# A change to a kernel

A Trainium2 kernel in raw Bass. Each change is traced through the code before it is run; then its result is given, and at the end why.

## The inputs

From the reference program:

~~~python
D_MODEL = 1024
BATCH = 1
SEQ = 1024
DEPTH = 1
N_MEM = 256
D_FF = 2816
D_POOL = 512
POOL_WINDOWS = (2, 4, 8, 16)
N_POOL_GROUPS = len(POOL_WINDOWS)
POOL_GROUP = D_POOL // N_POOL_GROUPS
D_SSM = 256
SSM_GROUP = 16
N_SSM_GROUPS = D_SSM // SSM_GROUP
SSM_STATE = 64
N_XHEADS = 4
XHEAD_DIM = D_MODEL // N_XHEADS
D_IN = D_POOL + D_SSM + 2 * D_MODEL
EPS = 1e-6
kernel_name = "hybrid_pool_s5_gated_encoder_layer"
~~~

The reference program's inputs, by name, type and shape:

~~~text
x: float32 [1, 1024, 1024]
mem: float32 [1, 256, 1024]
ffn1_norm: float32 [1, 1024]
ffn1_w_gate: float32 [1, 1024, 2816]
ffn1_w_up: float32 [1, 1024, 2816]
ffn1_w_down: float32 [1, 2816, 1024]
mix_norm: float32 [1, 1024]
w_in: float32 [1, 1024, 2816]
pool_w: float32 [1, 4, 128, 128]
pool_scale: float32 [1, 512]
w_pool_proj: float32 [1, 512, 1024]
ssm_a_re: float32 [1, 2, 16, 64]
ssm_a_im: float32 [1, 2, 16, 64]
ssm_log_dt: float32 [1, 2, 16]
ssm_b_re: float32 [1, 2, 16, 64, 16]
ssm_b_im: float32 [1, 2, 16, 64, 16]
ssm_c_re: float32 [1, 2, 16, 16, 64]
ssm_c_im: float32 [1, 2, 16, 16, 64]
ssm_d: float32 [1, 256]
w_glu_val: float32 [1, 256, 1024]
w_glu_gate: float32 [1, 256, 1024]
w_mix_out: float32 [1, 1024, 1024]
xattn_norm: float32 [1, 1024]
mem_norm: float32 [1, 1024]
w_q: float32 [1, 1024, 1024]
w_kv: float32 [1, 1024, 2048]
w_xo: float32 [1, 1024, 1024]
ffn2_norm: float32 [1, 1024]
ffn2_w_gate: float32 [1, 1024, 2816]
ffn2_w_up: float32 [1, 1024, 2816]
ffn2_w_down: float32 [1, 2816, 1024]
final_norm: float32 [1024]
~~~

## The kernel

This version passes the check below. Parts that the changes do not touch are left out, as marked.

~~~python
import numpy as np
import concourse.bass as bass
from concourse import mybir
from contextlib import ExitStack
F32 = mybir.dt.float32
F32R = mybir.dt.float32r
ALU = mybir.AluOpType
ACT = mybir.ActivationFunctionType
AX = mybir.AxisListType.X
P = 128
D = 1024
L = 1024
KT = D // P
HALF = 512
F_FF = 2816
FT = F_FF // P
N_MEM = 256
HEADS = 4
HD = D // HEADS
WINDOWS = (2, 4, 8, 16)
PAD = max(WINDOWS) // 2
G = 16
HG = 16
S = 64
T = P // HG
NC = L // T
PAIRS = G // 2
COLS = 2 * PAIRS
DIAGS = 2 * T - 1
EPS = 1e-6
RING = 6
KV_BUFFER = (0, 1, 2, 3, 0, 1, 2, 3, 0, 1, 2, 4, 0, 1, 2, 4)
# ... lines 33 to 38 stand in the diff
TWO_PI_HI = 6.28125
TWO_PI_LO = float(np.float32(2 * np.pi - 6.28125))
PI_IN = 3.1415925
GU_ORDER = ("w11", "w12", "s2", "s1", "w22", "s3", "s4")
GU_FIRST = ("s1", "s2", "s3", "w22", "w11", "w12", "s4")
GU_X = {"w11": ("b", 0), "w12": ("b", 1), "s4": ("b", 2), "s1": ("t", 0), "s3": ("t", 1), "w22": ("t", 2), "s2": ("t", 3)}
GU_N = 7 * FT
COPIES_FIRST, ADDS_FIRST, ADDS = 2, 9, 7
def combined_first(f, n):
    return f == 1 and n == 0
TURN_AT = ((5, 0), (5, 2), (5, 4), (5, 6), (7, 0), (7, 2), (7, 4), (7, 6))
KERN_AT = ((11, 0), (11, 1), (15, 0), (15, 1))
TURN_OUT = tuple((n + (i + 2) // 7, (i + 2) % 7) for n, i in TURN_AT)
DN = (((0,), 0, (((0, 1), 1), ((1, 1), 1)), 2),
      ((2, 3, 1), 1, (((1, 0), 1), ((1, 1), -1)), 0),
      ((2, 0, -1), 3, (((1, 1), 1),), 1),
      ((0, 3, 1), 2, (((0, 0), 1), ((1, 1), 1)), 3),
      ((3,), 0, (((0, 0), 1), ((1, 0), 1)), 4),
# ... lines 57 to 60 left out
DN_N = len(DN) * FP
# ... lines 62 to 82 left out
class Tally:
    def __init__(self, sem):
        self.sem, self.n = sem, 0
# ... lines 86 to 90 left out
class Pass:
    def __init__(self, kind, key, halves, raw):
        self.kind, self.key, self.halves, self.raw = kind, key, halves, raw
        self.landed, self.load_after, self.after, self.part = [], 0, [], 0
        self.high = self.sum = 0
        self.low = self.release = None
def stage_units():
    kv = [("v", k) for k in range(KT)] + [("k", m) for m in range(KT)]
    mix = [("w_in", 4), ("w_in", 5)] + [("w_in", m) for m in range(4)] + [("w_in", 6 + m) for m in range(KT)]
    mix += [("pool_proj", j) for j in range(KT // 2)]
    for j in range(KT // 2):
        mix += [("w_in", 14 + 2 * j), ("w_in", 15 + 2 * j)] + ([("glu", j)] if j < LATE_GLU else [])
    mix += [("glu", j) for j in range(LATE_GLU, KT // 2)]
    mix += [("mix_out", m) for m in range(KT)]
    att = [("w_q", m) for m in range(KT)] + [("w_xo", m) for m in range(KT)]
    return kv, mix + att
def weight_plan():
    ops, holder = [], [None] * RING
    landed, last_read = [0] * 8, [[None, None] for _ in range(4)]
    lows = {"pool": 0, "dve": 0}
    at = units = unit_hi = high = sums = 0
    def take(kind, key, count, raw, low_by="pool"):
        nonlocal at
        at += at % count
        op = Pass(kind, key, [(at + k) % RING for k in range(count)], raw)
        at += count
        op.after = [holder[h].release for h in op.halves if holder[h]]
        for h in op.halves:
            holder[h] = op
        lows[low_by] += 1
        op.low = low_by, lows[low_by]
        ops.append(op)
        return op
    def arrive(raw, loads):
        after = sorted({x for r in raw for x in last_read[r] if x})
        for r in raw:
            landed[r] += 16 * loads
        return after, [(r, landed[r]) for r in raw]
# ... lines 129 to 137 stand in the diff
        last_read[op.raw[0]] = [op.low, op.low]
    def ffn(f):
        nonlocal high, sums
        for n in range(FT):
            raw = [2 * ((n + 1 - f) % 2), 2 * ((n + 1 - f) % 2) + 1]
            after, where = arrive(raw, 1)
            order = GU_FIRST if combined_first(f, n) else GU_ORDER
            for i, name in enumerate(order):
                op = take("gu", (f, n, i, name), 1, raw)
                op.load_after, op.landed = after, where
                high += 1
                op.high, op.release = high, ("gstep", GU_N * f + 7 * n + i + 1)
                if name[0] == "s":
                    op.sum = sums + {"s1": 1, "s2": 2, "s3": 3, "s4": 5 if combined_first(f, n) else 4}[name]
            sums += 5 if combined_first(f, n) else 4
            for r in raw:
                last_read[r] = [op.low, op.low]
        first = 2 * (1 - f)
        for s, (w, *_) in enumerate(DN):
            for kp in range(FP):
                r = (first + (kp // 2 if s == 0 else (FP + 1) // 2 + (s - 1) * FP + kp)) % 4
                part = kp % 2 if s == 0 else 0
                after, where = arrive_part(r, part) if s == 0 else arrive([r], len(w[:2]))
                op = take("dn", (f, s, kp), 1, [r], "dve" if len(w) > 1 else "pool")
                op.load_after, op.landed, op.part = after, where, part
                high += 1
                op.high = high
                if len(w) > 1:
                    sums += 1
                    op.sum = sums
                op.release = (("dbank", DN_BANKS * f + MP * (s + 1)) if kp == FP - 1 else
                              ("dstep", DN_STEPS * f + (FP - 1) * s + kp + 1))
                if s == 0:
                    last_read[r][part] = op.low
                else:
# ... lines 173 to 180 stand in the diff
    ctx = ExitStack()
    with ctx:
        def sem(name):
            return ctx.enter_context(nc.semaphore(name))
        def tensors(where, specs):
            return [where.enter_context(nc.sbuf_tensor(n, s, d)) for n, s, d in specs]
        w_hi, w_lo, raw = tensors(ctx, [("w_hi", [P, RING, KP, P], F32R), ("w_lo", [P, RING, KP, P], F32R),
                                        ("raw", [P, 2, D], F32)])
        acc = tensors(ctx, [("acc", [P, L], F32)])[0]
        with ExitStack() as v:
            diag_hi, diag_lo = tensors(v, [("diag_hi", [P, L], F32R), ("diag_lo", [P, L], F32R)])
        sq, rn = tensors(ctx, [("sq", [P, L], F32), ("rn", [P, L], F32)])
        gains, ones, ident = tensors(ctx, [("gains", [P, 6, KT], F32), ("ones", [P, P], F32), ("ident", [P, P], F32)])
        ones_r, norm_hi, nidx, turn8 = tensors(ctx, [("ones_r", [P, P], F32R), ("norm_hi", [P, L // P], F32R),
                                                     ("nidx", [P, NC], F32), ("turn8", [P, COLS], F32)])
        pscale, m8, dskip, edge, eye = tensors(ctx, [
            ("pscale", [P, 4], F32), ("m8", [P, COLS], F32), ("dskip", [2 * HG, PAIRS], F32),
# ... lines 198 to 218 left out
        with ExitStack() as v:
            merged, mixed_hi, mixed_lo = tensors(v, [
                ("merged", [P, KT, L], F32), ("mixed_hi", [P, 4, L], F32R), ("mixed_lo", [P, 4, L], F32R)])
# ... lines 222 to 259 left out
        s_w_used, s_gstep, s_dstep, s_dbank = (sem(n) for n in ("w_used", "gu_op_done", "dn_step_done", "dn_bank_done"))
        released = {"used": s_w_used, "gstep": s_gstep, "dstep": s_dstep, "dbank": s_dbank}
        raw_landed = [sem(f"raw_landed{i}") for i in range(4)] + [sem(f"raw_second_landed{i}") for i in range(4)]
        s_w_hi, s_w_high, s_w_sum = (sem(n) for n in ("unit_hi_written", "block_hi_written", "w_blocks_summed"))
        s_w_low = {"pool": sem("w_lo_written_by_pool"), "dve": sem("w_lo_written_by_dve")}
        s_prod, s_free = sem("product_done"), sem("psum_pair_free")
        s_dve = sem("dve_step")
        s_d2a, s_a2d, s_d2p = sem("dve_for_act"), sem("act_for_dve"), sem("dve_for_pe")
        s_const, s_late, s_mem, s_pl, s_plc = (sem(n) for n in
            ("first_const_loaded", "const_loaded", "mem_loaded", "pl_loaded", "pl_c_loaded"))
        s_x, s_q, s_norm = [sem(f"x_loaded{m}") for m in range(KT)], sem("q_split"), sem("squares_summed")
        s_estore, s_tabst, s_fstore, s_kstore, s_mstore = (sem(n) for n in
            ("e_stored", "tab_stored", "f_stored", "k_stored", "m_stored"))
        s_kvraw, s_kvused = [sem(f"kv_w_loaded{b}") for b in range(5)], sem("kv_w_used")
        s_vhi, s_vlo, s_vstore, s_khi, s_klo, s_keyst, s_lastst = (sem(n) for n in
            ("v_hi_written", "v_lo_written", "v_stored", "keys_hi_written", "keys_lo_written", "keys_stored",
             "last_keys_stored"))
        s_msq, s_total, s_fac, s_fsp, s_mg, s_mn, s_xn = (sem(n) for n in
            ("mem_squared", "squares_totalled", "norm_on_diagonals", "first_norm_spread", "mem_scaled", "mem_normed",
             "x_normed"))
        s_pd, s_pa, s_den = sem("ssm_angles_ready"), sem("ssm_functions_done"), sem("ssm_denominators_done")
        s_small, s_kept, s_gains = sem("ssm_small_step"), sem("ssm_small_kept"), sem("gains_loaded")
        s_ee, s_turned, s_eout = sem("e_written"), sem("e_turned"), sem("e_copied")
        s_ca, s_kern, s_kout, s_kfinal = (sem(n) for n in
            ("f_written", "kernels_done", "kernels_copied", "kernels_final"))
        s_rot, s_trig = sem("rotation_ready"), sem("rotation_functions_done")
        s_hspill, s_hload, s_pw, s_sst, s_uld = (sem(n) for n in
            ("h_spilled", "h_reloaded", "pool_w_loaded", "s_stored", "u_loaded"))
        s_step = [sem("ssm_step_loaded0"), sem("ssm_step_loaded1")]
        s_yst, s_yld = [sem("y_stored0"), sem("y_stored1")], sem("y_loaded")
        s_k_in, s_v_in = [sem("k_loaded0"), sem("k_loaded1")], [sem("v_loaded0"), sem("v_loaded1")]
        s_final, s_out = sem("out_half_final"), sem("out_stored")
        s_scaled, s_rows, s_pfinal = sem("gain_applied"), sem("factors_copied"), sem("out_half_final_by_pool")
        s_prob, s_mixed = sem("probabilities_normalised"), sem("mixed_hi_written")
        s_tile, s_xf, s_xd, s_xt_hi, s_xt_lo, s_xb_hi, s_xb_lo, s_sq, s_sqadd = (sem(n) for n in
            ("x_tile_final", "x_scaled", "x_blocks_summed", "t_hi_written", "t_lo_written", "b_hi_written",
             "b_lo_written", "squared", "squares_added"))
        s_diag, s_spread, s_rn = sem("diag_written"), sem("norm_spread"), sem("norm_kept")
        s_gcopy, s_gadd, s_gate, s_silu, s_act, s_actst, s_act_g, s_gstore = (sem(n) for n in
            ("gu_bank_copied", "gu_bank_added", "gate_scaled", "silu_written", "act_written", "act_stored",
             "act_in_gate_written", "act_in_gate_stored"))
        s_acts = [[sem(f"acts_loaded{b}_{c}") for c in range(len(ACT_CHUNKS))] for b in range(4)]
        s_xre, s_a_hi, s_a_lo, s_dev = (sem(n) for n in ("x_reloaded", "act_hi_written", "act_lo_written", "dn_bank_added"))
        s_bgo, s_bhi, s_bsq, s_badd = (sem(n) for n in ("h_tiles_final", "next_hi_written", "h_squared", "h_squares_added"))
        block = ctx.enter_context(nc.Block())
        sums = ps[3]
        finished = {}
# ... lines 307 to 312 stand in the diff
            return ffn_ops[f][GU_N + d]
        def unit_views(op):
            h = op.halves[0]
            return [w[:, h:h + 2].rearrange("p r k c -> p (r k) c") for w in (w_hi, w_lo)]
        def raw_half(r):
            return raw[:, r] if r < 2 else raw2[:, r - 2]
        def raw_block(op, b):
            return raw_half(op.raw[b // 2])[:, (b % 2) * HALF:(b % 2 + 1) * HALF]
        def raw_part(op, k):
            return raw_half(op.raw[0])[:, (op.part + k) * HALF:(op.part + k + 1) * HALF]
        def block_of(op):
            f, n, _, name = op.key
            if not combined_first(f, n):
                return {"w11": 0, "w12": 1, "w22": 3, "s1": 2, "s2": 0, "s3": 2, "s4": 1}[name]
            return {"w11": 0, "w12": 1, "w22": 3, "s1": 2, "s2": 2, "s3": 2, "s4": 2}[name]
        def act_home(s, kp):
            if kp == FP - 1:
# ... lines 330 to 339 left out
        def acts_arrived(f, s, kp):
# ... lines 341 to 344 left out
            return s_acts[homes[s]][c], 16 * (f * homes.count(homes[s]) + homes[:s + 1].count(homes[s]))
        def pair_at(k):
            return ps[(k + sum(k >= finished["pairs", f] for f in range(2) if ("pairs", f) in finished)) % 4]
        def ffn_bank(f, *use):
            r = BANK_AT[f][use] % 8
            return ps[(finished["pairs", f] + f + r // 2) % 4][:, r % 2]
# ... lines 351 to 385 left out
        KEPT_AT, KV_ROOM = 5 * L, 2 * L
# ... lines 387 to 397 left out
        def kv_home(u):
            return (raw[:, 0], raw[:, 1], acc[:], start_room[:, KV_ROOM:KV_ROOM + D], sq[:])[KV_BUFFER[u]]
# ... lines 400 to 413 left out
        def _(pe):
            used, prod = Tally(s_w_used), Tally(s_prod)
            free, ready = Tally(s_free), Tally(s_d2p)
            owed = [0]
            passes = iter(plan)
# ... lines 419 to 430 left out
            def wait_low(op):
                by, count = op.low
                pe.wait_ge(s_w_low[by], count)
            def take_unit():
                op = next(passes)
                assert op.kind == "unit"
                wait_low(op)
                return unit_views(op)
# ... lines 439 to 444 left out
            def wait_dve():
                pe.wait_ge(s_d2p, ready.add())
# ... lines 447 to 465 left out
            def opening(xhi, xlo, order=None):
# ... lines 467 to 469 left out
                unit_product(xhi, xlo, each=lambda: sum_squares(L, ahead=1) if next(tile) == KT // 2 else None)
# ... lines 471 to 487 left out
            def ffn(f):
                finished["pairs", f] = prod.n
# ... lines 490 to 522 left out
                def gu_pass(op, bank, kp):
                    side, x = GU_X[op.key[3]]
# ... lines 525 to 535 left out
                first = [next(passes) for _ in range(7)]
                def first_pass(op, kp):
                    if kp == 0:
                        wait_bank("gu", 0, op.key[2])
                        wait_low(op)
                    gu_pass(op, ffn_bank(f, "gu", 0, op.key[2]), kp)
# ... lines 542 to 564 left out
                for n in range(1, FT):
                    for i, name in enumerate(GU_ORDER):
                        op = next(passes)
# ... lines 568 to 601 left out
                for d in range(apart):
                    op = next(passes)
# ... lines 604 to 609 left out
                if f:
                    ops = [next(passes) for _ in range(LAST_STEPS)]
# ... lines 612 to 718 left out
            def pool_mix(g):
# ... lines 720 to 723 left out
                finished["pool mix", g] = prod.n
# ... lines 725 to 736 left out
            def ssm_out(q):
                pair = take_pair()
                _, f_m, m_m, _ = step_sets[q % 2]
# ... lines 740 to 770 left out
                ssm_out(q)
            for j in range(EARLY_GATES, KT // 2):
                pool_proj()
            def glu(j):
                if j == 0:
                    wait_dve()
                whi, wlo = take_unit()
                for m2 in range(2):
                    for gv in range(2):
                        product(whi, wlo, y_hi, y_lo, 2, t0=4 * m2 + 2 * gv)
                        finished["glu value" if gv else "glu gate", 2 * j + m2] = prod.n
                owed[0] += 1
            for j in range(KT // 2):
                unit_product(ua_hi, ua_lo)
                unit_product(ua_hi, ua_lo)
                if j < LATE_GLU:
                    glu(j)
            for j in range(LATE_GLU, KT // 2):
# ... lines 789 to 794 stand in the diff
                if c == 0:
                    pe.wait_ge(s_q, 2 * (hd + 1))
                    pe.wait_ge(s_k_in[hd % 2], 32 * (hd // 2 + 1))
                for t in range(4):
                    cols = slice(c * HALF + t * P, c * HALF + (t + 1) * P)
                    out = pair[:, t // 2, (t % 2) * N_MEM:(t % 2 + 1) * N_MEM]
                    for d in range(2):
                        qh, ql = ua_hi[:, 2 * hd + d, cols], ua_lo[:, 2 * hd + d, cols]
                        mm(out, qh, k_hi[:, hd % 2, d], d == 0, False)
                        mm(out, qh, k_lo[:, hd % 2, d], False, False)
                        mm(out, ql, k_hi[:, hd % 2, d], False, d == 1, done=(d == 1 and t == 3))
                finished["scores", j] = prod.n
            def turn(j):
                pair = take_pair()
                pe.wait_ge(s_prob, j + 1)
                for t in range(4):
                    for mt in range(2):
                        ins = nc.tensor.transpose(pair[:, mt, t * P:(t + 1) * P],
# ... lines 813 to 815 left out
                finished["turn", j] = prod.n
            def attend(j):
# ... lines 818 to 829 left out
                finished["attend", j] = prod.n
# ... lines 831 to 847 left out
            def heads_ready():
                k = next(tile)
                if k == 0:
                    pe.wait_ge(s_free, finished["attend", 2 * HEADS - 3])
# ... lines 852 to 856 left out
            finished["w_xo"] = prod.n
# ... lines 858 to 860 left out
            assert next(passes, None) is None
        @block.sync
        def _(sp):
# ... lines 864 to 871 left out
            def act_load(f, s, c):
                k0, k1 = ACT_CHUNKS[c]
                t, k = act_home(s, k0)
                arrived, _ = acts_arrived(f, s, k0)
# ... lines 876 to 886 left out
            def room(op):
                for by, count in op.load_after:
                    sp.wait_ge(s_w_low[by], count)
# ... lines 890 to 920 left out
            for op in plan:
                if op.kind == "unit":
                    room(op)
                    sp.dma_start(raw_half(op.raw[0]), a["weights"][op.key]).then_inc(raw_landed[op.raw[0]], 16)
                elif op.kind == "gu":
                    f, n, i, _ = op.key
                    if i:
                        continue
                    if n == 1:
# ... lines 930 to 939 left out
                        else:
                            sp.wait_ge(s_prod, finished["w_xo"])
# ... lines 942 to 952 left out
                    for q, r in enumerate(op.raw):
                        sp.dma_start(raw_half(r), a[f"gu{f + 1}"][n, :, 2 * q:2 * q + 2, :].rearrange("p b x -> p (b x)")
                                     ).then_inc(raw_landed[r], 16)
                else:
                    f, s, kp = op.key
                    before_down(f, s * FP + kp)
                    room(op)
                    for k, b in enumerate(DN[s][0][:2]):
                        sp.dma_start(raw_part(op, k), a[f"dn{f + 1}"][b, kp]).then_inc(raw_landed[op.landed[0][0]], 16)
# ... lines 962 to 964 left out
                sp.dma_start(a["out"][m, :, HALF:L], h[:, m, HALF:L]).then_inc(s_out, 16)
            for k, m in enumerate(POOL_SECOND):
                sp.wait_ge(s_pfinal, k + 1)
                sp.dma_start(a["out"][m, :, HALF:L], h[:, m, HALF:L]).then_inc(s_out, 16)
            for k, m in enumerate(m for m in range(KT) if m not in POOL_FIRST):
                sp.wait_ge(s_final, len(second) + k + 1)
                sp.dma_start(a["out"][m, :, 0:HALF], h[:, m, 0:HALF]).then_inc(s_out, 16)
            sp.wait_ge(s_out, 16 * 2 * KT)
        @block.gpsimd
        def _(pool):
            add = nc.gpsimd.tensor_tensor
            def landed(op, k=None):
                for r, count in op.landed if k is None else op.landed[k:k + 1]:
                    pool.wait_ge(raw_landed[r], count)
            def low(op, src):
                h = op.halves[0]
                hi, lo = (w[:, h].rearrange("p k c -> p (k c)") for w in (w_hi, w_lo))
# ... lines 982 to 987 stand in the diff
                for name, count in op.after:
                    pool.wait_ge(released[name], count)
                if op.key == late_unit:
                    pool.wait_ge(s_prob, 2 * HEADS)
                nc.gpsimd.tensor_scalar(hi, src, 1.0, 0.0, ALU.mult, ALU.add).then_inc(s_w_hi, 1)
                pool.wait_ge(s_w_hi, op.high)
                add(lo, src, hi.bitcast(F32), op=ALU.subtract).then_inc(s_w_low["pool"], 1)
            def product(ops):
                by = {op.key[3]: op for op in ops}
                b = [raw_block(ops[0], k) for k in range(4)]
                n_sum = by["s1"].sum
                def total(out, x, y, op=ALU.add):
                    add(out, x, y, op=op).then_inc(s_w_sum, 1)
                def lower(name):
                    low(by[name], b[block_of(by[name])])
                late = ops[0].key[:2] == (1, 1)
                if late:
                    landed(ops[0])
                    lower("w11")
                landed(ops[0], 1)
                total(b[2], b[2], b[3])
                landed(ops[0], 0)
                if combined_first(*ops[0].key[:2]):
                    lower("s1")
                    pool.wait_ge(s_w_low["pool"], by["s1"].low[1])
                    total(b[2], b[2], b[0])
                    lower("s2")
                    pool.wait_ge(s_w_low["pool"], by["s2"].low[1])
                    pool.wait_ge(s_w_sum, n_sum + 1)
                    total(b[2], b[2], b[3], ALU.subtract)
                    lower("s3")
                    lower("w22")
                    pool.wait_ge(s_w_low["pool"], by["w22"].low[1])
# ... lines 1021 to 1028 left out
                else:
                    if not late:
                        lower("w11")
                    pool.wait_ge(s_w_low["pool"], by["w11"].low[1])
# ... lines 1033 to 1037 left out
                    pool.wait_ge(s_w_low["pool"], by["s1"].low[1])
                    pool.wait_ge(s_w_sum, n_sum + 1)
                    total(b[2], b[0], b[3], ALU.subtract)
                    pool.wait_ge(s_w_low["pool"], by["w12"].low[1])
# ... lines 1042 to 1045 left out
            def down(ops):
                def total(op):
                    w = DN[op.key[1]][0]
                    if len(w) > 1:
                        landed(op)
                        add(raw_part(op, 0), raw_part(op, 0), raw_part(op, 1),
                            op=ALU.add if w[2] > 0 else ALU.subtract).then_inc(s_w_sum, 1)
                for op in ops:
                    total(op)
                    if len(DN[op.key[1]][0]) == 1:
                        low(op, raw_part(op, 0))
            small = Tally(s_small)
            def link(ins, tally=small):
                tally.add()
                ins.then_inc(tally.sem, 1)
                pool.wait_ge(tally.sem, tally.at())
# ... lines 1062 to 1099 left out
            for out, x, y, op in (("qr", "t1", "t2", ALU.add), ("qi", "t2", "t1", ALU.subtract)):
# ... lines 1101 to 1105 left out
            for k, x, y, op in ((0, 0, 1, ALU.subtract), (1, 1, 0, ALU.add)):
# ... lines 1107 to 1113 left out
            late_unit = stage_units()[1].index(("w_xo", 2))
            stream = iter(plan)
            for op in stream:
                if op.kind == "unit":
                    unit(op)
                elif op.kind == "gu":
                    product([op] + [next(stream) for _ in range(6)])
                else:
                    down([op] + [next(stream) for _ in range(DN_N - 1)])
# ... lines 1123 to 1129 left out
        def _(act):
# ... lines 1131 to 1144 left out
            def finished_product(*name):
                act.wait_ge(s_prod, finished[name])
                return pair_at(finished[name] - 1)
# ... lines 1148 to 1154 left out
            k_c, k_s, _ = kept(start_room[:, KEPT_AT:KEPT_AT + L])
# ... lines 1156 to 1172 left out
            def block_high(op):
                if op.sum:
                    act.wait_ge(s_w_sum, op.sum)
                else:
                    for r, count in op.landed:
                        act.wait_ge(raw_landed[r], count)
                for name, count in op.after:
                    act.wait_ge(released[name], count)
                src = raw_block(op, block_of(op)) if op.kind == "gu" else raw_part(op, 0)
                nc.scalar.activation(w_hi[:, op.halves[0]].rearrange("p k c -> p (k c)"), src, ACT.Copy).then_inc(s_w_high, 1)
            def ffn(f, gi, weights_at, beside=lambda n, i: None, next_hi=None):
# ... lines 1184 to 1189 left out
                def splits(key):
                    for op in ops[weights_at.get(key, slice(0, 0))]:
                        block_high(op)
                def opening_raw():
                    for k in range(KP):
                        for j in range(2):
# ... lines 1196 to 1199 left out
                            nc.scalar.activation(X[j][:], h[:, m], ACT.Copy, scale=gain(m)).then_inc(s_xf, 1)
                            splits(("tile", m))
                        for j in range(2):
                            act.wait_ge(s_xd, 4 * (KP * f + k) + 2 * j + 2)
                            nc.scalar.activation(xt_hi[:, 2 * j:2 * j + 2, k], two(X[j]), ACT.Copy).then_inc(s_xt_hi, 1)
# ... lines 1205 to 1220 left out
                def block(k, b):
                    m, at = 2 * k + (b > 0), slice(HALF, L) if b == 2 else slice(0, HALF)
                    nc.scalar.activation(xb_hi[:, b, k], h[:, m, at], ACT.Copy, scale=gain(m)).then_inc(s_xb_hi, 1)
                def keys_high(j):
                    act.wait_ge(s_kvused, KT + 2 * j + 2)
                    nc.scalar.activation(k_out(j)[0], key_bank(j), ACT.Copy).then_inc(s_khi, 1)
                def values_high(t):
                    act.wait_ge(s_kvused, KT)
                    act.wait_ge(s_total, 2)
                    nc.scalar.activation(v_out(t)[0], ps[t][:], ACT.Copy, scale=mem_rows[:, t:t + 1]).then_inc(s_vhi, 1)
                def b_high(k):
                    act.wait_ge(s_xn, 2 * k + 2)
                    nc.scalar.activation(xb_hi[:, 0, k], h[:, 2 * k, 0:HALF], ACT.Copy).then_inc(s_xb_hi, 1)
                    nc.scalar.activation(xb_hi[:, 1:3, k], two(h[:, 2 * k + 1]), ACT.Copy).then_inc(s_xb_hi, 1)
                def t_high(k):
                    for j in range(2):
                        act.wait_ge(s_xd, 4 * k + 2 * j + 2)
                        nc.scalar.activation(xt_hi[:, 2 * j:2 * j + 2, k], two(h[:, 2 * k + j]), ACT.Copy).then_inc(s_xt_hi, 1)
                def opening_normalised():
                    act.wait_ge(s_fsp, 2)
                    act.wait_ge(s_pd, 3)
                    nc.scalar.activation(rn[:, 0:N_KEPT], start_room[:, KEPT_AT:KEPT_AT + N_KEPT], ACT.Copy).then_inc(s_kept, 1)
# ... lines 1243 to 1266 left out
                def copy(dst, n, i):
                    act.wait_ge(s_gstep, GU_N * f + 7 * n + i + 1)
                    nc.scalar.activation(dst, ffn_bank(f, "gu", n, i), ACT.Copy).then_inc(s_gcopy, 1)
# ... lines 1270 to 1317 left out
                if f == 0:
                    for q in range(MP):
                        act.wait_ge(s_bgo, MP + q + 1)
                        nc.scalar.activation(next_hi[:, 2 * q], h[:, 2 * q], ACT.Copy, scale=gains[:, gi + 1, 2 * q:2 * q + 1]
# ... lines 1322 to 1324 left out
                else:
                    for c, tiles in ((1, POOL_SECOND), (0, POOL_FIRST)):
                        for m in tiles:
                            at = slice(c * HALF, (c + 1) * HALF)
                            nc.scalar.activation(h[:, m, at], h[:, m, at], ACT.Copy, scale=gains[:, 5, m:m + 1]).then_inc(s_scaled, 1)
# ... lines 1330 to 1339 left out
            def factor_rows(c):
                act.wait_ge(s_fsp, 3 if c else 5)
                nc.scalar.activation(pool_factors(c), last_bank(1, c), ACT.Copy).then_inc(s_rows, 1)
# ... lines 1343 to 1372 left out
            def act_high(f, d):
# ... lines 1374 to 1378 left out
                else:
                    name, count = dn_op(f, d - 4).release
                    act.wait_ge(released[name], count)
                nc.scalar.activation(xt_hi[:, 3, d % 4], src, ACT.Copy).then_inc(s_a_hi, 1)
# ... lines 1383 to 1386 left out
            def finish_odd(d, f, next_hi, gi):
                first = FP * 5 + 5
                if first <= d < first + 2 * MP and (d - first) % 2 == 0:
                    m = d - first + 1
                    act.wait_ge(s_bgo, KT * f + m // 2 + 1)
                    if next_hi is not None:
                        nc.scalar.activation(next_hi[:, m], h[:, m], ACT.Copy, scale=gains[:, gi, m:m + 1]).then_inc(s_bhi, 1)
# ... lines 1394 to 1398 left out
            def beside_gate_up(n, i):
# ... lines 1400 to 1402 left out
                if (n, i) in TURN_OUT:
                    k = TURN_OUT.index((n, i))
                    act.wait_ge(s_turned, k + 1)
                    nc.scalar.activation(ee_quarter(k).rearrange("p c e x -> p (c e x)"), ffn_bank(0, "turn", k), ACT.Copy
# ... lines 1407 to 1433 left out
            def split_high(m, dst, gi):
                one(dst[:, m], h[:, m], ACT.Copy, scale=gains[:, gi, m:m + 1])
# ... lines 1436 to 1469 left out
            def gate(m):
                one(merged[:, KT - 1 - m], merged[:, KT - 1 - m], ACT.Sigmoid)
            def mixed_high(g):
                pair = finished_product("pool mix", g)
                nc.scalar.activation(mixed_hi[:, g], pair[:].rearrange("p c n -> p (c n)"), ACT.Copy, scale=pscale[:, g:g + 1]
# ... lines 1475 to 1479 left out
            act.wait_ge(s_prod, finished["pool mix", 3])
# ... lines 1481 to 1499 left out
            def high(m):
                run(ua_hi[:, KT - 1 - m], merged[:, KT - 1 - m], ACT.Copy)
            def last_gate(j):
                for m2 in range(2):
                    one(z_c[:, j % 2, m2], z_c[:, j % 2, m2], ACT.Sigmoid)
            def glu(m):
                run(z_b[:, m % 2], finished_product("glu gate", m)[:].rearrange("p c n -> p (c n)"), ACT.Sigmoid)
            for j in range(LATE_GLU):
                last_gate(j)
                for m2 in range(2):
                    glu(2 * j + m2)
            for j in range(LATE_GLU, KT // 2):
                last_gate(j)
            for m in range(2 * LATE_GLU, KT):
                for k in MERGED_SPLITS[m - 2 * LATE_GLU]:
                    high(k)
                if m >= 2 * LATE_GLU + 2:
                    act.wait_ge(s_free, finished["glu value", m - 2])
                glu(m)
# ... lines 1519 to 1524 stand in the diff
            for m in range(KT):
                load(d_h[m], h[:, m], s_hspill)
            root()
            act.wait_ge(s_hspill, 16 * KT * 2)
            act.wait_ge(s_vstore, 32)
            act.wait_ge(s_keyst, 32 * (KT // 2 - 1))
            act.wait_ge(s_lastst, 32)
            def load_k(hd):
                for src, dst in ((d_kv_hi, k_hi), (d_kv_lo, k_lo)):
                    load(dst[:, hd % 2].bitcast(F32), src[0].rearrange("p (m t) -> p m t", m=KT)[:, 2 * hd:2 * hd + 2],
                         s_k_in[hd % 2])
            def load_v(hd):
                for src, dst in ((d_kv_hi, v_hi), (d_kv_lo, v_lo)):
                    load(dst[:, hd % 2].bitcast(F32), src[1].rearrange("p (m d) -> p m d", m=2)[:, :, hd * HD:(hd + 1) * HD],
                         s_v_in[hd % 2])
            for hd in range(2):
                load_k(hd)
                load_v(hd)
            def split_q(m):
                one(ua_hi[:, m], sq[:], ACT.Copy)
# ... lines 1545 to 1552 left out
            def turned(j):
                run(pt(j)[0], finished_product("turn", j)[:], ACT.Copy)
# ... lines 1555 to 1559 left out
            for j in range(2 * HEADS):
# ... lines 1561 to 1568 left out
                run(ua_hi[:, 2 * hd:2 * hd + 2, cols], finished_product("attend", j)[:], ACT.Copy)
# ... lines 1570 to 1578 left out
        def _(dve):
            step, prod, free = Tally(s_dve), Tally(s_prod), Tally(s_free)
            to_act, from_act, to_pe = Tally(s_d2a), Tally(s_a2d), Tally(s_d2p)
            norms, tiles, finals = Tally(s_norm), Tally(s_tile), Tally(s_bgo)
            v = nc.vector
            def link(ins, tally=step):
                tally.add()
                ins.then_inc(tally.sem, 1)
                dve.wait_ge(tally.sem, tally.at())
# ... lines 1588 to 1611 left out
            def rounded(r, ang, k, tally=to_act):
                ts(k, ang, INV_2PI, ROUND, ALU.mult, ALU.add)
                ts(k, k, ROUND, None, ALU.subtract)
# ... lines 1615 to 1635 left out
            def factor_diag(sums, w, signal=None):
# ... lines 1637 to 1640 left out
                tt(z, y, norm_hi[:, 0:n].bitcast(F32), ALU.subtract)
# ... lines 1642 to 1687 left out
            def complex_mult_re(re, ar, ai, br, bi, tmp):
                tt(re, ar, br)
                tt(tmp, ai, bi)
                tt(re, re, tmp, ALU.subtract)
            def complex_mult_im(im, ar, ai, br, bi, tmp, tally=step, neg=False):
                tt(im, ar, bi)
                tt(tmp, ai, br)
                if neg:
                    stt(im, im, -1.0, tmp, ALU.mult, ALU.subtract, tally=tally)
# ... lines 1697 to 1716 left out
            def rotation_angles(dr):
# ... lines 1718 to 1720 left out
                ts(t_s, t_s, ROUND, None, ALU.subtract)
# ... lines 1722 to 1788 left out
            def boundary(dst_hi, dst_lo, gi, new):
                def low(m):
                    wait_act()
                    stt(dst_lo[:, m], h[:, m], gains[:, gi, m:m + 1], dst_hi[:, m].bitcast(F32),
                        ALU.mult, ALU.subtract, tally=to_pe)
# ... lines 1794 to 1798 left out
                for m in range(KT):
                    new(m)
                    first()
                    if m:
                        low(m - 1)
                low(KT - 1)
# ... lines 1805 to 1816 left out
            def ffn(f, gi, new=None, behind=lambda n: None, next_lo=None):
# ... lines 1818 to 1825 left out
                def x_sums(k, x, y):
                    if f:
                        dve.wait_ge(s_xf, 2 * k + 2)
                    count = 4 * (KP * f + k)
                    v.tensor_tensor(x[:, C0], x[:, C0], x[:, C1], ALU.subtract).then_inc(s_xd, 1)
                    dve.wait_ge(s_xd, count + 1)
                    v.tensor_tensor(x[:, C1], y[:, C1], x[:, C1], ALU.subtract).then_inc(s_xd, 1)
                    dve.wait_ge(s_xd, count + 2)
                    v.scalar_tensor_tensor(out=y[:, C1], in0=x[:, C0], scalar=-1.0, in1=y[:, C1],
                                           op0=ALU.mult, op1=ALU.subtract).then_inc(s_xd, 1)
                    dve.wait_ge(s_xd, count + 3)
                    v.scalar_tensor_tensor(out=y[:, C0], in0=y[:, C1], scalar=-1.0, in1=y[:, C0],
                                           op0=ALU.mult, op1=ALU.subtract).then_inc(s_xd, 1)
                def x_sums_low(k, x, y):
                    for j, src in enumerate((x, y)):
                        dve.wait_ge(s_xt_hi, 2 * (KP * f + k) + j + 1)
                        v.tensor_tensor(xt_lo[:, 2 * j:2 * j + 2, k], two(src), xt_hi[:, 2 * j:2 * j + 2, k].bitcast(F32),
                                        ALU.subtract).then_inc(s_xt_lo, 1)
# ... lines 1844 to 1848 left out
                def x_low(k, b):
                    m, at = 2 * k + (b > 0), C1 if b == 2 else C0
                    dve.wait_ge(s_xb_hi, 2 * KP * f + (2 * KP + k if b == 2 else 2 * k + b) + 1)
                    v.scalar_tensor_tensor(out=xb_lo[:, b, k], in0=h[:, m, at], scalar=gains[:, gi, m:m + 1],
                                           in1=xb_hi[:, b, k].bitcast(F32), op0=ALU.mult, op1=ALU.subtract).then_inc(s_xb_lo, 1)
                def b_low(k):
                    for j in range(2):
                        dve.wait_ge(s_xb_hi, 2 * k + j + 1)
                        m = 2 * k + j
                        if j == 0:
                            out, x, hi = xb_lo[:, 0, k], h[:, m, C0], xb_hi[:, 0, k]
                        else:
                            out, x, hi = xb_lo[:, 1:3, k], two(h[:, m]), xb_hi[:, 1:3, k]
                        v.tensor_tensor(out, x, hi.bitcast(F32), ALU.subtract).then_inc(s_xb_lo, 1)
                def keys_low(j):
                    dve.wait_ge(s_khi, j + 1)
                    hi, lo = k_out(j)
                    v.tensor_tensor(lo, key_bank(j), hi.bitcast(F32), ALU.subtract).then_inc(s_klo, 1)
                def values_low(t):
                    dve.wait_ge(s_vhi, t + 1)
                    hi, lo = v_out(t)
                    v.scalar_tensor_tensor(out=lo, in0=ps[t][:], scalar=mem_rows[:, t:t + 1], in1=hi.bitcast(F32),
                                           op0=ALU.mult, op1=ALU.subtract).then_inc(s_vlo, 1)
# ... lines 1872 to 2073 left out
            def act_sum(k, last=False):
# ... lines 2075 to 2084 left out
                if k == 3:
                    tt(x[:, C1], x[:, C1], y[:, C1], ALU.subtract)
                if k == 4:
                    v.tensor_tensor(y[:, C0], y[:, C0], x[:, C0], ALU.subtract).then_inc(s_act, 1)
            def act_low(f, d):
                dve.wait_ge(s_a_hi, DN_N * f + d + 1)
                v.tensor_tensor(xt_lo[:, 3, d % 4], acts_at(d // FP, d % FP), xt_hi[:, 3, d % 4].bitcast(F32),
                                ALU.subtract).then_inc(s_a_lo, 1)
            def w_low(f, d):
                op = dn_op(f, d)
                if op.low[0] == "dve":
                    h = op.halves[0]
                    hi, lo = (w[:, h].rearrange("p k c -> p (k c)") for w in (w_hi, w_lo))
                    dve.wait_ge(s_w_high, op.high)
                    v.tensor_tensor(lo, raw_part(op, 0), hi.bitcast(F32), ALU.subtract).then_inc(s_w_low["dve"], 1)
# ... lines 2100 to 2106 left out
            def next_low(f, q, m, dst_lo, gi):
                if m >= KT - 2:
                    by, count = dn_op(f, DN_N - 2 if m == KT - 1 else DN_N - 3).low
                    dve.wait_ge(s_w_low[by], count)
                dve.wait_ge(s_bhi, q + 1)
                stt(dst_lo[:, m], h[:, m], gains[:, gi, m:m + 1], ua_hi[:, m].bitcast(F32), ALU.mult, ALU.subtract, tally=to_pe)
# ... lines 2113 to 2138 left out
            tt(pw_lo[:], pw_raw[:], pw_hi[:].bitcast(F32), ALU.subtract)
# ... lines 2140 to 2142 left out
            def pool(g):
# ... lines 2144 to 2156 left out
                stt(nxt[:, PAD:PAD + L], cur[:, PAD:PAD + L], 1.0 / w, mx_v[:, PAD:PAD + L], ALU.mult, ALU.subtract)
                if g >= 2:
                    dve.wait_ge(s_prod, finished["pool mix", g - 2])
                hi, lo = pooled[:, g % 2, 0], pooled[:, g % 2, 1]
                cp(hi, nxt[:, PAD:PAD + L])
                tt(lo, nxt[:, PAD:PAD + L], hi.bitcast(F32), ALU.subtract, tally=to_pe)
            def pool_mixed(g):
                pair = wait_product()
                dve.wait_ge(s_mixed, g + 1)
                stt(mixed_lo[:, g], pair, pscale[:, g:g + 1], mixed_hi[:, g].bitcast(F32), ALU.mult, ALU.subtract, tally=free)
# ... lines 2167 to 2171 left out
            def gate(m):
                tt(merged[:, KT - 1 - m], wait_product(), rn[:], tally=free)
                first()
            def project(m):
                tt(merged[:, KT - 1 - m], merged[:, KT - 1 - m], wait_product(), tally=free)
# ... lines 2177 to 2180 left out
            for q in range(PAIRS):
# ... lines 2182 to 2191 left out
                tt(sw[:, 1], sw[:, 1], st_[:, 0], ALU.subtract)
# ... lines 2193 to 2198 left out
                tt(sx[:, 0, :, 1:], sw[:, 0], sw[:, 1], ALU.subtract)
# ... lines 2200 to 2221 left out
            tt(y_lo[:], y_g[:], y_hi[:].bitcast(F32), ALU.subtract, tally=to_pe)
            def merged_low(m):
                wait_act()
                at = KT - 1 - m
                tt(ua_lo[:, at], merged[:, at], ua_hi[:, at].bitcast(F32), ALU.subtract, tally=to_pe)
# ... lines 2227 to 2230 left out
            def glu(j, m2):
# ... lines 2232 to 2236 left out
                tt(z_a[:, m2], wait_product(), z_b[:, m2], tally=free)
                tt(merged[:, m], merged[:, m], z_a[:, m2], ALU.add)
                if j >= LATE_GLU:
                    first()
            for j in range(LATE_GLU):
                last_gate(j)
                for _ in range(2):
                    wait_act()
                for m2 in range(2):
                    glu(j, m2)
            for j in range(LATE_GLU, KT // 2):
                last_gate(j)
            for _ in range(KT - 2 * LATE_GLU):
                wait_act()
            for m in range(2 * LATE_GLU, KT):
                for k in MERGED_SPLITS[m - 2 * LATE_GLU]:
                    merged_low(k)
# ... lines 2254 to 2259 stand in the diff
            def evac_q(m, product=None, factor=rn[:], tally=free):
                tt(sq[:], wait_product() if product is None else product, factor, tally=tally)
                first()
                wait_act()
                tt(ua_lo[:, m], sq[:], ua_hi[:, m].bitcast(F32), ALU.subtract, tally=q_ready)
            probs = Tally(s_prob)
            def scores_max(j):
                pair = wait_product()
                assert prod.n == finished["scores", j]
                low = stat[:, j % 2]
                link(v.tensor_reduce(low[:, 0], pair.rearrange("p (t n) -> p t n", t=4), AX, ALU.max))
                ts(low[:, 1], low[:, 0], -(HD ** -0.5), None, tally=to_act)
            def scores_read():
                wait_act()
                first(free)
            def normalise(j):
                low = stat[:, j % 2]
                link(v.reciprocal(low[:, 0], low[:, 2]))
                tt(prob[:, j % 2], prob[:, j % 2], low[:, 0].unsqueeze(2).to_broadcast([P, 4, N_MEM]), tally=probs)
            def low_half(lo, hi):
                pair = wait_product()
                wait_act()
                tt(lo, pair.rearrange("p (c n) -> p c n", c=2), hi.bitcast(F32), ALU.subtract, tally=free)
# ... lines 2283 to 2294 left out
            for j in range(2 * HEADS):
# ... lines 2296 to 2308 left out
                if j == 2 * HEADS - 3:
                    pairs = []
                    for _ in range(2):
# ... lines 2312 to 2314 left out
                    for pair, (lo, hi) in zip(pairs[::-1], (pt(j + 1)[::-1], attended)):
                        link(v.tensor_tensor(lo, pair[:], hi.bitcast(F32), ALU.subtract), free)
# ... lines 2317 to 2324 left out
def pack(inputs):
    w = {k: np.asarray(x)[0] for k, x in inputs.items() if k.startswith(("w_", "ffn")) and np.asarray(x).ndim == 3}
    kv, rest = stage_units()
# ... lines 2328 to 2330 left out
    out = np.empty((len(kv + rest), P, D), np.float32)
    for u, (n, m) in enumerate(kv + rest):
# ... lines 2333 to 2340 left out
        elif n == "mix_out":
# ... lines 2342 to 2352 left out
def kernel(**inputs):
# ... lines 2354 to 2380 left out
    for g, w in enumerate(WINDOWS):
        for side, t in enumerate((np.arange(PAD), np.arange(L - PAD, L))):
            count = np.minimum(t + w - w // 2, L) - np.maximum(t - w // 2, 0)
            edge[g, side] = w / count
    arrays["edge"] = A(np.broadcast_to(edge, (P, 4, 2, PAD)))
    nc = bacc.Bacc("TRN2", target_bir_lowering=False, num_devices=1)
    aps = {n: nc.dram_tensor(f"in_{n}", x.shape, F32, kind="ExternalInput").ap() for n, x in arrays.items()}
    aps["out"] = nc.dram_tensor("out", (KT, P, L), F32, kind="ExternalOutput").ap()
# ... lines 2389 to 2391 left out
~~~

## The check

Each version is built for the chip and then run in the instruction-level simulator with its race detector on. The run must end, and the outputs must be finite and agree with the reference within bounds. A version can fail by a data race, a semaphore race, a deadlock, NaN or inf, wrong values, a read of memory that it has not written, or a refusal by the build. The simulator fills memory that was never written with NaN and refuses most reads of bytes that still belong to an earlier tile.

## Change 1, to the kernel above

~~~diff
--- before.py
+++ after.py
@@ -33,6 +33,7 @@
 KP, FP, MP = KT // 2, FT // 2, KT // 2
 EARLY_GATES = 2
 LATE_GLU = 2
+BESIDE_SPLITS = ("mix_out", 1)
 MERGED_SPLITS = ((0,), (1,), (2, 3), ())
 INV_2PI = float(np.float32(1 / (2 * np.pi)))
 ROUND = 1.5 * 2.0 ** 23
@@ -129,9 +130,9 @@
     def arrive_part(r, part):
         landed[r + 4 * part] += 16
         return [last_read[r][part]], [(r + 4 * part, landed[r + 4 * part])]
-    def unit():
+    def unit(by="pool"):
         nonlocal units, unit_hi
-        op = take("unit", units, 2, [units % 2])
+        op = take("unit", units, 2, [units % 2], by)
         op.load_after, op.landed = arrive(op.raw, 1)
         units, unit_hi = units + 1, unit_hi + 1
         op.high, op.release = unit_hi, ("used", units)
@@ -173,8 +174,8 @@
                     last_read[r] = [op.low, op.low]
     _, rest = stage_units()
     ffn(0)
-    for _ in rest:
-        unit()
+    for key in rest:
+        unit("dve" if key == BESIDE_SPLITS else "pool")
     ffn(1)
     return ops
 def build(nc, a):
@@ -307,6 +308,7 @@
         plan = weight_plan()
         ffn_ops = [[op for op in plan if op.kind != "unit" and op.key[0] == f] for f in range(2)]
         assert all(len(x) == GU_N + DN_N for x in ffn_ops)
+        beside_splits = next(op for op in plan if op.kind == "unit" and stage_units()[1][op.key] == BESIDE_SPLITS)
         def gu_op(f, n, i):
             return ffn_ops[f][7 * n + i]
         def dn_op(f, d):
@@ -789,6 +791,8 @@
                 glu(j)
             for m in range(KT):
                 unit_product(ua_hi, ua_lo, each=wait_dve if m == 0 else None, order=range(KT - 1, -1, -1))
+                if m == 0:
+                    finished["merged split"] = ready.n
             def scores(j):
                 hd, c = j // 2, j % 2
                 pair = take_pair()
@@ -982,6 +986,9 @@
                 pool.wait_ge(s_w_high, op.high)
                 add(lo, src, hi.bitcast(F32), op=ALU.subtract).then_inc(s_w_low["pool"], 1)
             def unit(op):
+                if op.low[0] == "dve":
+                    pool.wait_ge(s_d2p, finished["merged split"])
+                    return
                 hi, lo = (w.rearrange("p k c -> p (k c)") for w in unit_views(op))
                 src = raw_half(op.raw[0])
                 landed(op)
@@ -1519,6 +1526,14 @@
             for m in range(4, KT):
                 wait_dve()
                 high(m)
+                if m == 4:
+                    op = beside_splits
+                    for r, count in op.landed:
+                        act.wait_ge(raw_landed[r], count)
+                    for name, count in op.after:
+                        act.wait_ge(released[name], count)
+                    nc.scalar.activation(unit_views(op)[0].rearrange("p k c -> p (k c)"), raw_half(op.raw[0]), ACT.Copy
+                                         ).then_inc(s_w_hi, 1)
             for m in range(KT):
                 load(h[:, m], d_h[m], s_hload)
             boundary(ub_hi, 2)
@@ -2254,6 +2269,10 @@
                 glu(m // 2, m % 2)
             for k in range(4, KT):
                 merged_low(k)
+            op = beside_splits
+            hi, lo = (w.rearrange("p k c -> p (k c)") for w in unit_views(op))
+            dve.wait_ge(s_w_hi, op.high)
+            v.tensor_tensor(lo, raw_half(op.raw[0]), hi.bitcast(F32), ALU.subtract).then_inc(s_w_low["dve"], 1)
             dve.wait_ge(s_hload, 16 * KT)
             boundary(ub_hi, ub_lo, 2, lambda m: residual(m, 1.0))
             q_ready = Tally(s_q)
~~~

### Trace

1. The diff, hunk by hunk.
- Hunk 1: adds the constant `BESIDE_SPLITS = ("mix_out", 1)`.
- Hunk 2: `unit(by)` passes `by` to `take`, so `op.low` counts on `lows["dve"]` or `lows["pool"]`. `op.high` still counts on `unit_hi`.
- Hunk 3: that one unit is taken with "dve".
- Hunk 4: finds the op as `beside_splits`.
- Hunk 5: PE records `finished["merged split"] = ready.n` after mix_out 0.
- Hunk 6: Pool skips the unit and waits on `s_d2p`.
- Hunk 7: ACT, after `high(4)`, writes the two w_hi halves and increments `s_w_hi`.
- Hunk 8: DVE, after the merged lows, writes the two w_lo halves and increments `s_w_low["dve"]`.

2. Position in the plan. With LATE_GLU = 2 the units run ..., w_in 20, w_in 21, glu 2, glu 3, mix_out 0, mix_out 1, mix_out 2. Each takes two halves of RING = 6, so the previous holder is three units back. mix_out 0 follows w_in 21, mix_out 1 follows glu 2, and mix_out 2 follows glu 3. Raw halves alternate, so mix_out 1's raw half was last read by glu 3's low, and mix_out 0's by glu 2's low.

3. Low counts. Is the dve count in the order of DVE execution? ffn(0) "dve" blocks come first in the plan, then this unit, then ffn(1). DVE runs its `w_low` of ffn 0 before this point and those of ffn 1 after it. `wait_low` on PE reads `by, count = op.low`, and `room` on sync does `for by, count in op.load_after`. Both select the right semaphore, so mix_out 3's load waits for DVE's read of the raw half. The later "pool" counts drop by one together with the skipped increment. The counts agree.

4. Operands. ACT copies fp32 [128, 1024] from SBUF to the F32R w_hi. DVE subtracts `hi.bitcast(F32)` into w_lo. `unit_views` and `raw_half` give 1024 columns each, since KP * P * 2 = 1024. Both engines may access SBUF. No space is added.

5. Data order for ACT's write. It waits for `raw_landed` at the op's count and for `released` of glu 2, so the halves are free of PE reads and the source is present. DVE waits `s_w_hi >= op.high` before its subtract. PE waits for the dve low, which follows that wait, so w_hi is covered too. w_lo halves: ACT's wait on glu 2's release precedes the increment DVE awaits. This data path closes.

6. Can it deadlock? Pool's `finished["merged split"]` is PE's tally of `s_d2p` after the eight `each=wait_dve` calls of mix_out 0. DVE reaches it by `merged_low(7)`, which needs ACT's highs. ACT's split needs mix_out 1's load, which needs glu 3's low; Pool does that before the skipped unit. The name is set while the PE block is traced, before the Pool block. No cycle shows.

7. The semaphore `s_w_hi` now has two incrementers. Let H be mix_out 0's `op.high`; mix_out 1's is H+1 and mix_out 2's is H+2. First the later side: may Pool's increment for mix_out 2 pass ACT's? Pool first waits for the merged split count. `merged_low(5)` follows ACT's `high(5)`, issued after the split on ACT. The Trainium skill gives ScalarE a strict FIFO queue, so ACT's increment is before that count. This side is ordered.

8. Now the earlier side. Pool for mix_out 0 issues its hi write with `.then_inc(s_w_hi, 1)` and waits for value H, as the plain unit code does, before it subtracts `hi`. The value beforehand is H-1. If ACT's increment arrives while Pool's hi write is in flight, the value becomes H by ACT's increment, and Pool's wait passes with its own write unfinished. What orders mix_out 0's hi increment before ACT's split?

9. Go through ACT's predecessors.
- `raw_landed` for mix_out 1: the load waits only for glu 3's low, which Pool performs before mix_out 0.
- `released["used"]`: glu 2, an earlier PE unit.
- ACT's `glu(7)` needs the product "glu gate" 7, of PE unit glu 3, hence glu 3's low.
- `wait_dve` for `high(4)` rests on the first of DVE's late `glu` results, which needs "glu value" 4, of unit glu 2.

None of these needs mix_out 0. PE's wait on mix_out 0's low comes after glu 3, and ACT waits for none of mix_out 0's products.

10. Does Pool's order help? Pool does mix_out 0 after glu 3's low, waiting for its own load and w_in 21's release, but that places Pool behind others, not ahead of ACT. Usually Pool is early, since ACT still has the late glu work to do. That is timing only. The lines that attach the owed `used` increments are left out; if glu 2's increment were deferred into mix_out 0's products it would order this, but `owed[0] += 1` per unit and the products of glu 3 between make that unlikely.

11. Other waits on `s_w_hi`: DVE's for H+1 needs both increments, so it is safe. `s_d2p` gains only a reader, and its count grows monotonically.

12. Weighing. Data paths, counts and progress close. What remains is Pool's wait for H in mix_out 0, which either Pool's own increment or ACT's can meet, with no printed line ordering the two. The values would normally be right, so the race detector would be the first to object. The forecast is a semaphore race on `s_w_hi`; the doubt is the hidden release code and whether the detector judges by order or by the times seen.

Verdict before the run: it fails with a semaphore race (chance of passing: 30 in 100).

### Result

The version failed with a semaphore race.

~~~text
SemaphoreRace: Activation (I-14528) increments semaphore 112:unit_hi_written from 31 to 32 and is not ordered after Pool (I-12195)'s wait for it >= 31, which can be met by Pool (I-12193) (incremented it to 31) and also by this update: on hardware the wait may pass after either.
~~~

## Trying a fix

Steps 8 and 9 found it: Pool's wait for 31 is `pool.wait_ge(s_w_hi, op.high)` in mix_out 0 (31st unit), and ACT's 31-to-32 increment is the new split's. ACT must first see Pool's increment; a wait for `op.high - 1` supplies that order.

~~~diff
--- before.py
+++ after.py
@@ -1529,4 +1529,5 @@
                 if m == 4:
                     op = beside_splits
+                    act.wait_ge(s_w_hi, op.high - 1)
                     for r, count in op.landed:
                         act.wait_ge(raw_landed[r], count)
~~~

ACT's increment now follows all 31 Pool increments, so it comes after those that Pool's wait counted. Mix_out 0's high write needs only its load and w_in 21's release, so no cycle appears. Counts and space stay unchanged. The remaining risk is Pool's increment to 33 against DVE's wait for 32: it follows ACT's split through `high(5)` and `merged_low(5)`, partly left-out lines, so it is likely ordered after both counted increments. Chance of passing: 87 in 100.

The patched version passed the check.

The run confirms that ordering ACT's increment after Pool's hi write of mix_out 0 cures the fault; it was not run on a chip. The split stays on ACT and DVE, but its overlap with that Pool write is given up. "ACT must first see Pool's increment" is too strong: order after Pool's wait, or a semaphore of ACT's own, would also do. "Needs only" omits Pool's own earlier work, glu 3's low included. The order for 33 leaned on left-out lines.

## Why change 1 failed

The message applies the rule for a wait for at least a count: an increment that the wait did not count is safe when it is ordered after the wait, or after the increments that the wait counted. It races only when it is ordered after neither, as ACT's was here. Before the change Pool was the one incrementer of `unit_hi_written`, so its own program order kept each later increment behind each wait.

On a chip the wait may pass early, as the message says. Whether data then goes wrong is unclear (not run). Pool's subtract reads partitions its own cores wrote, and the Trainium skill page "GPSIMD Engine Reference" places the stale reads it describes between different cores.

The trace in hindsight. The forecast was right. Steps 8 and 9 decided it. Step 6's eight `wait_dve` calls rest on the left-out body of `unit_product`; step 10's "make that unlikely" was a guess about left-out release code, and the result settles that this code gives no order. It also settles the doubt whether the detector judges by order or by the times seen: the increments came in the harmless order and were still refused. The late side, closed in step 7, is not named by the message, and the patched version passed with that side unchanged.

To carry over. When work moves to another engine and keeps incrementing the old engine's counting semaphore, check for each wait on it, and each increment that the wait does not count, that the increment is ordered after the wait, or after the increments it counted, even if totals agree; here the wait just before the moved unit was exposed.
